# A change to a kernel

A Trainium2 kernel in Tile. Each change is traced through the code before it is run; then its result is given, and at the end why.

## The reference

~~~python
import math
import jax, jax.numpy as jnp
from jax import lax
import numpy as np
D_MODEL = 1024
BATCH = 1
SEQ = 512
DEPTH = 1
PLE_DIM = 256
CHUNK = 128
A_GROUPS = 8
A_GROUP_DIM = D_MODEL // A_GROUPS
A_WIDTH = A_GROUPS * A_GROUP_DIM
B_HEADS = 8
B_QK_DIM = 64
B_V_DIM = 2 * B_QK_DIM
B_QK_WIDTH = B_HEADS * 2 * B_QK_DIM
B_WIDTH = B_HEADS * B_V_DIM
Q_BLOCK = 128
ROPE_THETA = 10000.0
LN_EPS = 1e-5
RMS_EPS = 1e-5
DEEPNORM_ALPHA = (2 * DEPTH) ** 0.25
DEEPNORM_BETA = (8 * DEPTH) ** -0.25
IN_SIZES = (A_WIDTH, A_WIDTH, A_WIDTH, B_QK_WIDTH, B_QK_WIDTH, B_WIDTH, B_WIDTH, D_MODEL, D_MODEL)
IN_WIDTH = sum(IN_SIZES)
IN_OFFSETS = tuple(int(o) for o in np.cumsum(IN_SIZES)[:-1])
B_V_OFFSET = 3 * A_WIDTH + 2 * B_QK_WIDTH
kernel_name = "hybrid_gmlp_diffattn_gated_deepnorm"
def layer_norm(x, g, b):
    xf = x.astype(jnp.float32)
    mu = jnp.mean(xf, axis=-1, keepdims=True)
    xc = xf - mu
    var = jnp.mean(xc * xc, axis=-1, keepdims=True)
    y = xc * lax.rsqrt(var + LN_EPS) * g.astype(jnp.float32) + b.astype(jnp.float32)
    return y.astype(x.dtype)
def rms_norm(x, g):
    xf = x.astype(jnp.float32)
    y = xf * lax.rsqrt(jnp.mean(xf * xf, axis=-1, keepdims=True) + RMS_EPS) * g.astype(jnp.float32)
    return y.astype(x.dtype)
def rope_tables(positions, dim):
    inv_freq = ROPE_THETA ** (-jnp.arange(0, dim, 2, dtype=jnp.float32) / dim)
    ang = positions.astype(jnp.float32)[..., None] * inv_freq
    return jnp.cos(ang), jnp.sin(ang)
def apply_rope(t, cos, sin):
    c = cos[:, :, None, None, :].astype(t.dtype)
    s = sin[:, :, None, None, :].astype(t.dtype)
    t1, t2 = jnp.split(t, 2, axis=-1)
    return jnp.concatenate([t1 * c - t2 * s, t2 * c + t1 * s], axis=-1)
def diff_attention(q, k, v, lam):
    bn, s_len = q.shape[0], q.shape[1]
    nb = s_len // Q_BLOCK
    qb = q.reshape(bn, nb, Q_BLOCK, B_HEADS, 2, B_QK_DIM).transpose(1, 0, 2, 3, 4, 5)
    starts = jnp.arange(nb, dtype=jnp.int32) * Q_BLOCK
    kpos = jnp.arange(s_len, dtype=jnp.int32)
    def block(args):
        qblk, start = args
        qpos = start + jnp.arange(Q_BLOCK, dtype=jnp.int32)
        mask = kpos[None, :] <= qpos[:, None]
        sc = jnp.einsum("bqhmd,bkhmd->bhmqk", qblk, k,
                        preferred_element_type=jnp.float32)
        sc = jnp.where(mask, sc, -jnp.inf)
        pr = jax.nn.softmax(sc, axis=-1)
        a = pr[:, :, 0] - lam * pr[:, :, 1]
        return jnp.einsum("bhqk,bkhd->bqhd", a.astype(v.dtype), v)
    o = lax.map(block, (qb, starts))
    return o.transpose(1, 0, 2, 3, 4).reshape(bn, s_len, B_HEADS, B_V_DIM)
def setup_inputs(seed: int = 0) -> dict:
    key = jax.random.key(seed)
    ks = jax.random.split(key, 24)
    f32 = jnp.float32
    nrm = lambda k, shape, scale: jax.random.normal(k, shape, f32) * scale
    x = nrm(ks[0], (BATCH, SEQ, D_MODEL), 1.0)
    p = nrm(ks[1], (DEPTH, BATCH, SEQ, PLE_DIM), 1.0)
    offset = jax.random.randint(ks[2], (BATCH, 1), 0, 1024, dtype=jnp.int32)
    positions = offset + jnp.arange(SEQ, dtype=jnp.int32)[None, :]
    w_in = nrm(ks[3], (DEPTH, D_MODEL, IN_WIDTH), D_MODEL ** -0.5)
    w_in = w_in.at[:, :, B_V_OFFSET:B_V_OFFSET + B_WIDTH].multiply(DEEPNORM_BETA)
    a_ln_g = 1.0 + nrm(ks[4], (DEPTH, A_WIDTH), 0.05)
    a_ln_b = nrm(ks[5], (DEPTH, A_WIDTH), 0.02)
    a_w_s = nrm(ks[6], (DEPTH, A_GROUPS, CHUNK, CHUNK), CHUNK ** -0.5)
    a_b_s = 1.0 + nrm(ks[7], (DEPTH, A_GROUPS, CHUNK), 0.1)
    b_lam_q1 = nrm(ks[8], (DEPTH, B_QK_DIM), 0.1)
    b_lam_k1 = nrm(ks[9], (DEPTH, B_QK_DIM), 0.1)
    b_lam_q2 = nrm(ks[10], (DEPTH, B_QK_DIM), 0.1)
    b_lam_k2 = nrm(ks[11], (DEPTH, B_QK_DIM), 0.1)
    b_subln_g = 1.0 + nrm(ks[12], (DEPTH, B_V_DIM), 0.05)
    w_branch_a = nrm(ks[13], (DEPTH, A_WIDTH, D_MODEL), A_WIDTH ** -0.5 * DEEPNORM_BETA)
    w_branch_b = nrm(ks[14], (DEPTH, B_WIDTH, D_MODEL), B_WIDTH ** -0.5 * DEEPNORM_BETA)
    w_out = nrm(ks[15], (DEPTH, D_MODEL, D_MODEL), D_MODEL ** -0.5 * DEEPNORM_BETA)
    w_ple = nrm(ks[16], (DEPTH, PLE_DIM, D_MODEL), PLE_DIM ** -0.5 * DEEPNORM_BETA)
    w_ple_gate = nrm(ks[17], (DEPTH, D_MODEL, D_MODEL), D_MODEL ** -0.5)
    ln_g = 1.0 + nrm(ks[18], (DEPTH, D_MODEL), 0.05)
    ln_b = nrm(ks[19], (DEPTH, D_MODEL), 0.02)
    return {"x": x, "p": p, "positions": positions, "w_in": w_in,
            "a_ln_g": a_ln_g, "a_ln_b": a_ln_b, "a_w_s": a_w_s, "a_b_s": a_b_s,
            "b_lam_q1": b_lam_q1, "b_lam_k1": b_lam_k1, "b_lam_q2": b_lam_q2, "b_lam_k2": b_lam_k2,
            "b_subln_g": b_subln_g, "w_branch_a": w_branch_a, "w_branch_b": w_branch_b,
            "w_out": w_out, "w_ple": w_ple, "w_ple_gate": w_ple_gate,
            "ln_g": ln_g, "ln_b": ln_b}
def reference(x, p, positions, w_in, a_ln_g, a_ln_b, a_w_s, a_b_s,
              b_lam_q1, b_lam_k1, b_lam_q2, b_lam_k2, b_subln_g,
              w_branch_a, w_branch_b, w_out, w_ple, w_ple_gate, ln_g, ln_b):
    bn, s_len, _ = x.shape
    n_chunks = s_len // CHUNK
    cos, sin = rope_tables(positions, B_QK_DIM)
    causal_chunk = jnp.tril(jnp.ones((CHUNK, CHUNK), dtype=bool))
    for i in range(DEPTH):
        lam_init = 0.8 - 0.6 * math.exp(-0.3 * i)
        h = x @ w_in[i]
        ua, va, za, qh, kh, vh, zb, ga, gb = jnp.split(h, IN_OFFSETS, axis=-1)
        ua = jax.nn.gelu(ua, approximate=False)
        va = layer_norm(jax.nn.gelu(va, approximate=False), a_ln_g[i], a_ln_b[i])
        vc = va.reshape(bn, n_chunks, CHUNK, A_GROUPS, A_GROUP_DIM)
        ws = jnp.where(causal_chunk, a_w_s[i], 0.0)
        sa = jnp.einsum("gts,bnsgc->bntgc", ws, vc) + a_b_s[i].T[:, :, None]
        ya = ua * sa.reshape(bn, s_len, A_WIDTH) * jax.nn.silu(za)
        q = apply_rope(qh.reshape(bn, s_len, B_HEADS, 2, B_QK_DIM), cos, sin) * (B_QK_DIM ** -0.5)
        k = apply_rope(kh.reshape(bn, s_len, B_HEADS, 2, B_QK_DIM), cos, sin)
        lam = (jnp.exp(jnp.sum(b_lam_q1[i].astype(jnp.float32) * b_lam_k1[i].astype(jnp.float32)))
               - jnp.exp(jnp.sum(b_lam_q2[i].astype(jnp.float32) * b_lam_k2[i].astype(jnp.float32)))
               + lam_init)
        o = diff_attention(q, k, vh.reshape(bn, s_len, B_HEADS, B_V_DIM), lam)
        o = rms_norm(o, b_subln_g[i]) * (1.0 - lam_init)
        yb = o.reshape(bn, s_len, B_WIDTH) * jax.nn.silu(zb)
        merged = jax.nn.sigmoid(ga) * (ya @ w_branch_a[i]) + jax.nn.sigmoid(gb) * (yb @ w_branch_b[i])
        mix_out = merged @ w_out[i]
        ple = jax.nn.sigmoid(x @ w_ple_gate[i]) * (p[i] @ w_ple[i])
        x = layer_norm(DEEPNORM_ALPHA * x + mix_out + ple, ln_g[i], ln_b[i])
    return x
_drawn_inputs = setup_inputs
def setup_inputs(seed=0):
    import zlib
    import numpy as np
    out = dict(_drawn_inputs(seed))
    spreads = {}
    factors = {'a_ln_g': 36.242,
     'a_ln_b': 64.0,
     'a_b_s': 8.0,
     'b_lam_q1': 7.441,
     'b_lam_k1': 24.402,
     'b_lam_q2': 38.399,
     'b_lam_k2': 12.436,
     'b_subln_g': 21.502,
     'ln_b': 2.847}
    for name, (base, spread) in spreads.items():
        noise = np.random.default_rng([zlib.crc32(name.encode()), seed]).standard_normal(out[name].shape)
        drawn = base * np.exp(spread * noise) if base else spread * noise
        out[name] = __import__('jax').numpy.asarray(drawn.astype(out[name].dtype))
    for name, factor in factors.items():
        out[name] = (out[name] * factor).astype(out[name].dtype)
    return out
~~~

## The kernel

This version passes the check below. Parts that the changes do not touch are left out, as marked.

~~~python
import heapq
import math
from contextlib import ExitStack
import numpy as np
import concourse.bass as bass
import concourse.tile as tile
from concourse import mybir
from concourse._compat import with_exitstack
from concourse.masks import make_identity
F32 = mybir.dt.float32
F32R = mybir.dt.float32r
BF16 = mybir.dt.bfloat16
I32 = mybir.dt.int32
AF = mybir.ActivationFunctionType
OP = mybir.AluOpType
AX = mybir.AxisListType
P = 128
D = 1024
T = 512
KT = D // P
NT = T // P
NH = 8
DK = 64
HALF = DK // 2
PLE = 256
ALPHA = 2.0 ** 0.25
LAM_INIT = 0.2
EPS = 1e-5
BIG = 1e30
WARM = 9
GATE = 3
HIGH = (2,)
LOW = (12,)
ROPE = (2, 6, 8, 14, 18, 24)
EARLY = 1
BEGIN = 14
STRETCH = 1.0
PERIOD = (13, 16, 20, 23)
COMBINE = (10, 10, 13, 11)
TURN = (23, 24, 32, 27)
VALUES = (34, 36, 41, 41)
TAIL = (2, 14, 26, 44)
SPLITS = ((4, 7), (13, 16))
SPATIAL = (160, 22)
def two_pi_parts():
    rest, parts = 2.0 * math.pi, []
    for bits in (5, 1, 7, 7):
        e = math.floor(math.log2(rest)) - bits + 1
        q = math.floor(rest / 2.0 ** e) * 2.0 ** e
        parts.append(q)
        rest -= q
    parts.append(float(np.float32(rest)))
    return parts
def feature_units(off, n):
    return [("f", [off + g * P + c for c in range(P)]) for g in range(n)]
def rope_units(off, pair):
    out = []
    for a in range(2):
        cols = []
        for hd in range(2):
            for m in range(2):
                base = off + (2 * pair + hd) * P + m * DK + a * HALF
                cols += list(range(base, base + HALF))
        out.append(("f", cols))
    return out
def token_units(off):
    return [("t", off + c * T, kk) for c in range(2) for kk in range(4)]
UA, VA, ZA, QO, KO, VO, ZB, GA, GB = (i * D for i in range(9))
QUARTERS = {"11": (0, 1), "21": (2, 3), "12": (4, 5), "22": (6, 7)}
CHAINS = (("a", "11"), ("c", "21"), ("a", "12"), ("b", "22"), ("a", "22"), ("b", "12"), ("a", "21"))
def plan():
    units, steps = [], []
    def add(name, w, us):
        for u in us:
            steps.append((name, len(units), "", None))
            units.append((w, u))
    def quad(name, w, us):
        first, last = len(units), {}
        units.extend((w, u) for u in us)
        for chain, quarter in CHAINS:
            for j in range(2):
                steps.append((name, first + QUARTERS[quarter][j], chain, last.get((chain, j))))
                last[chain, j] = len(steps) - 1
    v = token_units(VO)
    for kk in range(4):
        add("v", "in", (v[kk], v[4 + kk]))
    for p in range(4):
        add("k", "in", rope_units(KO, p))
        add("q", "in", rope_units(QO, p))
        add("zb", "in", feature_units(ZB + 2 * p * P, 2))
        if p == 0:
            add("ua", "in", feature_units(UA, EARLY))
    add("ua", "in", feature_units(UA + EARLY * P, KT - EARLY))
    add("za", "in", feature_units(ZA, 8))
    quad("va", "in", token_units(VA))
    quad("ga", "in", token_units(GA))
    quad("gb", "in", token_units(GB))
    quad("pg", "pg", token_units(0))
    add("ple", "ple", [("p", 0), ("p", 1)])
    add("wa", "a", token_units(0))
    add("wb", "b", token_units(0))
    add("out", "out", token_units(0))
    return units, steps
UNITS, STEPS = plan()
FOLLOWS = {step[3]: i for i, step in enumerate(STEPS) if step[3] is not None}
def pack(ws):
    out = np.empty((len(UNITS), P, 1024), np.float32)
    for i, (w, u) in enumerate(UNITS):
        a = ws[w]
        if u[0] == "f":
            cols = u[1]
            if cols[-1] - cols[0] == P - 1:
                s = a[:, cols[0]:cols[0] + P]
            else:
                s = a[:, cols]
            out[i] = s.reshape(KT, P, P).transpose(1, 0, 2).reshape(P, 1024)
        elif u[0] == "t":
            _, c, kk = u
            s = a[2 * kk * P:(2 * kk + 2) * P, c:c + T]
            out[i] = s.reshape(2, P, T).transpose(1, 0, 2).reshape(P, 1024)
        else:
            s = a[:, u[1] * T:(u[1] + 1) * T]
            out[i] = s.reshape(2, P, T).transpose(1, 0, 2).reshape(P, 1024)
    return out
def bcast(ap, n, parts=P):
    return bass.AP(tensor=ap.tensor, offset=ap.offset, ap=[[0, parts], [1, n]])
@with_exitstack
def hybrid_layer(ctx: ExitStack, tc: tile.TileContext, a, out: bass.AP):
    nc = tc.nc
    pe, dve, act, pool, sp = nc.tensor, nc.vector, nc.scalar, nc.gpsimd, nc.sync
    ctx.enter_context(tc.manual_schedule())
    consts = ctx.enter_context(tc.tile_pool(name="consts", bufs=1))
    wraw = ctx.enter_context(tc.tile_pool(name="wraw", bufs=3))
    wsp = ctx.enter_context(tc.tile_pool(name="wsp", bufs=4))
    big = ctx.enter_context(tc.tile_pool(name="big", bufs=1))
    psum = ctx.enter_context(tc.tile_pool(name="psum", bufs=1, space=bass.MemoryType.PSUM))
    dram = ctx.enter_context(tc.tile_pool(name="dram", bufs=1, space=bass.MemoryType.DRAM))
    def pbank(tag, bufs):
        return psum.tile([P, T], F32, tag=tag, name=f"ps_{tag}", bufs=bufs)
    def pp():
        return pbank("pp", 3)
    def main_banks():
        return [pp(), pp(), pp(), pbank("tx", 1)]
    def other_banks():
        return [pbank("sc", 2), pbank("sc", 2), pbank("tr", 1), pbank("po", 1)]
    clock = [0, 0]
    agenda = []
    def later(n, fn, *args):
        clock[1] += 1
        heapq.heappush(agenda, (clock[0] + n, clock[1], fn, args))
    def product(ps, s, m, start, stop, read_within=False):
        pe.matmul(ps, s, m, start=start, stop=stop, skip_group_check=read_within)
        clock[0] += 1
        while agenda and agenda[0][0] <= clock[0]:
            _, _, fn, args = heapq.heappop(agenda)
            fn(*args)
    def flush():
        while agenda:
            _, _, fn, args = heapq.heappop(agenda)
            fn(*args)
    def three(ps, s_h, s_l, m_h, m_l, first, last, read_within=False):
        product(ps, s_h, m_h, first, False, read_within)
        product(ps, s_h, m_l, False, False, read_within)
        product(ps, s_l, m_h, False, last, read_within)
    W = a["w"]
    raw, split = {}, {}
    cursor = [0]
    def cut(h, l, x):
        act.activation(h, x, AF.Copy)
        dve.tensor_tensor(out=l, in0=x, in1=h.bitcast(F32), op=OP.subtract)
    sums = []
    def load(u, pieces=1):
        if u >= len(STEPS) or u in raw or STEPS[u][3] is not None:
            return
        _, unit, chain, _ = STEPS[u]
        if chain == "a":
            if not sums:
                return
            r = sums[0].tile([P, 1024], F32, name="wa", tag="wa", bufs=3)
        else:
            r = wraw.tile([P, 1024], F32, name="wr", tag="wr")
        n = 1024 // pieces
        raw[u] = r
        for j in range(pieces):
            sp.dma_start(out=r[:, j * n:(j + 1) * n], in_=W[unit][:, j * n:(j + 1) * n])
            yield
    def follow(u):
        if u in FOLLOWS:
            raw[FOLLOWS[u]] = raw[u]
            pool.dma_start(out=raw[u], in_=W[STEPS[FOLLOWS[u]][1]], accum_op=OP.add)
    def parts_of(u):
        h = wsp.tile([P, 1024], F32R, name="wh", tag="wh")
        l = wsp.tile([P, 1024], F32R, name="wl", tag="wl")
        split[u] = (h, l)
        return h, l
    def prep(u, pieces=1):
        if u < len(STEPS) and u not in split:
            run(load(u))
            h, l = parts_of(u)
            n = 1024 // pieces
            for j in range(pieces):
                s = slice(j * n, (j + 1) * n)
                cut(h[:, s], l[:, s], raw[u][:, s])
                yield
            follow(u)
    def spread(u, high=HIGH[0], low=LOW[0]):
        if u >= len(STEPS) or u in split:
            return
        h, l = parts_of(u)
        def high_part():
            act.activation(h, raw[u], AF.Copy)
        def low_part():
            dve.tensor_tensor(out=l, in0=raw[u], in1=h.bitcast(F32), op=OP.subtract)
            follow(u)
        later(high, high_part)
        later(low, low_part)
    def next_unit(name):
        u = cursor[0]
        assert STEPS[u][0] == name, (STEPS[u][0], name)
        cursor[0] += 1
        for g in (prep(u), prep(u + 1), prep(u + 2), load(u + 3), load(u + 4), load(u + 5)):
            run(g)
        spread(u + 3)
        return split.pop(u)
    def next_pair(name):
        u = cursor[0]
# ... lines 227 to 232 left out
        def ask(at, v, chains):
            if v < len(STEPS) and STEPS[v][2] in chains:
                later(at, lambda: run(load(v)))
# ... lines 236 to 243 left out
    def run(gen):
        for _ in gen:
            pass
    def feature_group(ps, name, mh, ml):
        h, l = next_unit(name)
        for k in range(KT):
            s = slice(k * P, (k + 1) * P)
            three(ps, h[:, s], l[:, s], mh[:, k, :], ml[:, k, :], k == 0, k == KT - 1)
    def token_chunk(banks, name, sh, sl):
        for k in range(KT):
            if k % 2 == 0:
                h, l = next_unit(name)
            m = slice((k % 2) * T, (k % 2 + 1) * T)
            for t in range(NT):
                ts = slice(t * P, (t + 1) * P)
                three(banks[t], sh[:, k, ts], sl[:, k, ts], h[:, m], l[:, m], k == 0, k == KT - 1)
    zeros = big.tile([P, T], BF16, name="zeros", tag="Y")
# ... lines 261 to 264 left out
    xh = big.tile([P, KT, T], F32R, name="xh", tag="X0")
    xl = big.tile([P, KT, T], F32R, name="xl", tag="X1")
    xr = big.tile([P, KT, T], F32, name="xr", tag="U")
# ... lines 268 to 270 left out
        sp.dma_start(out=xr[:, k, :], in_=a["xT"][k * P:(k + 1) * P, :])
# ... lines 272 to 281 left out
    ident = consts.tile([P, P], F32, name="ident")
    make_identity(nc, ident)
    mask = consts.tile([P, T], F32, name="mask")
# ... lines 285 to 287 left out
    mhalf = consts.tile([P, 8], F32, name="mhalf")
    pool.memset(mhalf, -0.5)
    halfpi = consts.tile([P, 1], F32, name="halfpi")
    pool.memset(halfpi, math.pi / 2)
    cs = consts.tile([P, T], F32, name="cs")
    sn = consts.tile([P, T], F32, name="sn")
    invf = consts.tile([P, 1], F32, name="invf")
    g08 = consts.tile([P, 1], F32, name="g08")
    lamv = consts.tile([P, 4, DK], F32, name="lamv")
    def load_constants():
        sp.dma_start(out=sn.bitcast(I32), in_=bcast(a["pos"], T))
        sp.dma_start(out=invf, in_=a["invf"])
        sp.dma_start(out=g08, in_=a["subln_g"].rearrange("a p -> p a"))
        for i, n in enumerate(("q1", "k1", "q2", "k2")):
            sp.dma_start(out=lamv[:, i, :], in_=bcast(a["lam_" + n], DK))
    yb = big.tile([P, NH, T], F32, name="yb", tag="Y")
    attn = ExitStack()
    ap_ = attn.enter_context(tc.tile_pool(name="attn", bufs=1))
    v = ap_.tile([P, NT, D], F32, name="v")
    def small(shape, name, bufs=6):
        return consts.tile(shape, F32, name=name, tag=name, bufs=bufs)
    def rope_tables():
        ang = ap_.tile([P, T], F32, name="ang", tag="m", bufs=6)
        n = ap_.tile([P, T], F32, name="nn", tag="m", bufs=6)
        magic = 1.5 * 2.0 ** 23
        near = float(np.float32(2 * math.pi))
        def angles():
            dve.tensor_copy(ang, sn.bitcast(I32))
            dve.tensor_scalar(out=ang, in0=ang, scalar1=invf[:, 0:1], scalar2=None, op0=OP.mult)
        def reduce(parts):
            dve.tensor_scalar(out=n, in0=ang, scalar1=1.0 / (2 * math.pi), scalar2=magic,
                              op0=OP.mult, op1=OP.add)
            dve.tensor_scalar(out=n, in0=n, scalar1=magic, scalar2=None, op0=OP.subtract)
            for c in parts:
                dve.scalar_tensor_tensor(out=ang, in0=n, scalar=-c, in1=ang, op0=OP.mult, op1=OP.add)
        def sines():
            pi32 = float(np.float32(math.pi))
            dve.tensor_scalar(out=ang, in0=ang, scalar1=pi32, scalar2=-pi32, op0=OP.min, op1=OP.max)
            dve.scalar_tensor_tensor(out=n, in0=ang, scalar=-1.0, in1=ang, op0=OP.mult, op1=OP.max)
            act.activation(sn, ang, AF.Sin)
            act.activation(cs, n, AF.Sin, bias=halfpi[:, 0:1], scale=-1.0)
# ... lines 329 to 333 left out
    neglam = consts.tile([P, 1], F32, name="neglam")
    def lam():
        d = small([P, 2], "lamd", 1)
        e = small([P, 2], "lame", 1)
        junk = small([P, DK], "junk", 1)
        for i in range(2):
            dve.tensor_tensor(out=junk, in0=lamv[:, 2 * i, :], in1=lamv[:, 2 * i + 1, :], op=OP.mult)
            dve.tensor_reduce(out=d[:, i:i + 1], in_=junk, axis=AX.X, op=OP.add)
        act.activation(e, d, AF.Exp)
        dve.tensor_tensor(out=neglam, in0=e[:, 1:2], in1=e[:, 0:1], op=OP.subtract)
        dve.tensor_scalar(out=neglam, in0=neglam, scalar1=-LAM_INIT, scalar2=None, op0=OP.add)
        dve.tensor_scalar(out=g08, in0=g08, scalar1=1.0 - LAM_INIT, scalar2=None, op0=OP.mult)
    def values_of_x():
        def out_of(c, t, bank):
            act.activation(v[:, t, c * T:(c + 1) * T], bank, AF.Copy)
        banks = (main_banks(), other_banks())
# ... lines 350 to 360 left out
    xsd = dram.tile([2, 8, P, T], F32, name="xsd")
    def quarter(k, t):
        return xr[:, k:k + 2, t * 2 * P:(t + 1) * 2 * P]
    def sums_of_x():
        made = {}
        def piece(kp, j):
# ... lines 367 to 370 left out
            m = ap_.tile([P, 2, 2 * P], F32, name="p0", tag="p0", bufs=3)
            h = ap_.tile([P, 2, 2 * P], F32R, name="p1", tag="p1", bufs=3)
            l = ap_.tile([P, 2, 2 * P], F32R, name="at", tag="at", bufs=2)
            made[j] = m
            dve.tensor_tensor(out=m, in0=x, in1=y, op=op)
            def store(i, part):
                act.dma_start(out=xsd[i, 2 * j + kp], in_=part.rearrange("p a b -> p (a b)").bitcast(F32))
            def high():
                act.activation(h, m, AF.Copy)
                store(0, h)
            def low():
                dve.tensor_tensor(out=l, in0=m, in1=h.bitcast(F32), op=OP.subtract)
                later(5, store, 1, l)
# ... lines 384 to 388 left out
    def rope(name, p):
        A, B = pp(), pp()
        m, parts = [], []
        def turn(bank, table):
            m.append(ap_.tile([P, T], F32, name="m", tag="m", bufs=6))
            dve.tensor_tensor(out=m[-1], in0=bank, in1=table, op=OP.mult)
        def join():
            pool.tensor_tensor(out=m[0], in0=m[0], in1=m[3], op=OP.subtract)
            pool.tensor_tensor(out=m[2], in0=m[2], in1=m[1], op=OP.add)
        def high():
            for j in range(2):
                h = ap_.tile([P, T], F32R, name=f"h{j}", tag=f"h{j}")
                act.activation(h, m[2 * j], AF.Copy)
                parts.append(h)
        def low():
            for j in range(2):
                l = ap_.tile([P, T], F32R, name=f"l{j}", tag=f"l{j}")
                pool.tensor_tensor(out=l, in0=m[2 * j], in1=parts[j].bitcast(F32), op=OP.subtract)
                parts.append(l)
        def stack():
            for hd in range(2):
                s = ap_.tile([P, 2, T], F32R, name=name, tag=name, bufs=3)
# ... lines 411 to 420 left out
        def swap(h):
            s = ap_.tile([P, 2, T], F32R, name="kx", tag="kx", bufs=3)
            stacks["kx", h] = s
            k = stacks["k", h]
            for b in range(2):
                sp.dma_start(out=s[b * DK:(b + 1) * DK, :, :].bitcast(F32),
                             in_=k[(1 - b) * DK:(2 - b) * DK, :, :].bitcast(F32))
# ... lines 428 to 437 left out
    def gate_b(p):
        banks = [pp(), pp()]
        for bank in banks:
            feature_group(bank, "zb", xh, xl)
        def out_of():
            for i, bank in enumerate(banks):
                act.activation(yb[:, 2 * p + i, :], bank, AF.Silu)
        later(GATE, out_of)
    def attention(p, begin, stretch=1.0):
        todo = {}
        def scores(h, i):
            n = (i + 1) * P
            N = max(n, 2 * P)
# ... lines 451 to 456 left out
            pr = [ap_.tile([P, T], F32, name=f"p{m}", tag=f"p{m}", bufs=3) for m in range(2)]
# ... lines 458 to 468 left out
        def combine(h, i):
# ... lines 470 to 476 left out
            dve.tensor_scalar(out=rho, in0=r1, scalar1=st[:, 2:3], scalar2=neglam[:, 0:1],
                              op0=OP.mult, op1=OP.mult)
            dve.reciprocal(out=todo["r0", h][:, i:i + 1], in_=st[:, 2:3])
            dve.scalar_tensor_tensor(out=pr[0][:, :n], in0=pr[1][:, :n], scalar=rho[:, 0:1],
                                     in1=pr[0][:, :n], op0=OP.mult, op1=OP.add)
            todo[h, i] = pr[0]
        def transposes(h, i):
            n = (i + 1) * P
            ad = todo[h, i]
            tr = pbank("tr", 1)
            for j in range(i + 1):
                pe.transpose(tr[:, j * P:(j + 1) * P], ad[:, j * P:(j + 1) * P], ident)
            at = ap_.tile([P, T], F32, name="at", tag="at", bufs=2)
            act.activation(at[:, :n], tr[:, :n], AF.Copy)
            todo[h, i] = at
        def values(h, i):
            at = todo.pop((h, i))
            if i == 0:
                todo["po", h] = pbank("po", 1)
            po = todo["po", h]
            for j in range(i + 1):
                pe.matmul(po[:, i * P:(i + 1) * P], at[:, j * P:(j + 1) * P],
                          v[:, j, h * P:(h + 1) * P], start=j == 0, stop=j == i)
        def squares(h):
            po = todo.pop(("po", h))
            r0 = todo.pop(("r0", h))
            on = ap_.tile([P, NT, P], F32, name="on", tag="on")
            dve.tensor_tensor(out=on, in0=po.rearrange("p (i d) -> p i d", i=NT),
                              in1=r0[:, :, None].to_broadcast([P, NT, P]), op=OP.mult)
            dve.tensor_scalar(out=on, in0=on, scalar1=2.0 ** 64, scalar2=-2.0 ** 64, op0=OP.min, op1=OP.max)
            sq = ap_.tile([P, NT, P], F32, name="sq", tag="at", bufs=2)
            act.activation(sq, on, AF.Square, scale=2.0 ** -8)
            todo["sq", h] = on, sq
        def norm(h):
# ... lines 511 to 514 left out
            dve.tensor_reduce(out=ss, in_=sq, axis=AX.X, op=OP.add)
            dve.tensor_scalar(out=ok, in0=ss, scalar1=2.0 ** 112, scalar2=None, op0=OP.is_lt)
            dve.tensor_scalar(out=ss, in0=ss, scalar1=2.0 ** 112, scalar2=2.0 ** 16 / P,
                              op0=OP.min, op1=OP.mult)
            dve.tensor_scalar(out=ss, in0=ss, scalar1=EPS, scalar2=None, op0=OP.add)
            pool.tensor_tensor(out=f, in0=ss, in1=mhalf[:, :NT], op=OP.pow)
            pool.tensor_tensor(out=f, in0=f, in1=ok, op=OP.mult)
            todo["f", h] = f
        def scale(h):
            on, _ = todo["sq", h]
            f = todo.pop(("f", h))
            pool.tensor_tensor(out=on, in0=on, in1=f[:, :, None].to_broadcast([P, NT, P]), op=OP.mult)
        def turned(h):
            on, _ = todo.pop(("sq", h))
            tr = pbank("tx" if h < NH - 1 else "tr", 1)
            for i in range(NT):
                pe.transpose(tr[:, i * P:(i + 1) * P], on[:, i, :], ident)
            act.activation(on, tr.rearrange("p (i d) -> p i d", i=NT), AF.Copy, scale=g08[:, 0:1])
            z = yb[:, h, :].rearrange("p (i d) -> p i d", i=NT)
            pool.tensor_tensor(out=z, in0=z, in1=on, op=OP.mult)
        at = begin
        for hd in range(2):
# ... lines 537 to 551 left out
    ua = big.tile([P, KT, T], F32, name="ua", tag="U")
    def ua_out(g, bank):
        act.activation(ua[:, g, :], bank, AF.Copy)
    def ua_groups(groups):
        for g in groups:
            bank = pp()
            feature_group(bank, "ua", xh, xl)
            later(2, ua_out, g, bank)
# ... lines 560 to 567 left out
    attention(3, BEGIN, STRETCH)
    ua_groups(range(EARLY, KT))
    def ua_gelu(g):
        act.activation(ua[:, g, :], ua[:, g, :], AF.Gelu)
    def za_groups(groups, tile_of):
        def gate_a(g, bank):
            sz = tile_of()
            act.activation(sz, bank, AF.Silu)
            def times():
                dve.tensor_tensor(out=ua[:, g, :], in0=ua[:, g, :], in1=sz, op=OP.mult)
            later(4, times)
        for g in groups:
            bank = pp()
            feature_group(bank, "za", xh, xl)
            later(2, gate_a, g, bank)
    for g in range(KT):
        later(4 + 2 * g, ua_gelu, g)
    za_groups(range(4), lambda: ap_.tile([P, T], F32, name="sz", tag="m", bufs=6))
    flush()
    attn.close()
    post = ctx.enter_context(tc.tile_pool(name="post", bufs=1))
    sums.append(post)
    def tmp(name):
        return post.tile([P, T], F32, name=name, tag="t", bufs=6)
    xsh = post.tile([P, 4, 4, 2 * P], F32R, name="xsh", tag="P0")
    xsl = post.tile([P, 4, 4, 2 * P], F32R, name="xsl", tag="P1")
    first_of_sums = min(u for u in range(len(STEPS)) if STEPS[u][2])
    for u in range(first_of_sums, first_of_sums + 2):
        run(load(u))
    def load_sum(c):
        for i, part in enumerate((xsh, xsl)):
            sp.dma_start(out=part[:, c].rearrange("p (e a) t -> p e (a t)", e=2).bitcast(F32),
                         in_=xsd[i, 2 * c:2 * c + 2].rearrange("e p t -> p e t"))
    for i, c in enumerate((0, 2, 1, 3)):
        later(30 + 26 * i, load_sum, c)
    va = post.tile([P, NT, D], F32, name="va", tag="V")
    ga_t = post.tile([P, D], F32, name="ga_t", tag="g")
    ba_t = post.tile([P, D], F32, name="ba_t", tag="b")
    aux = post.tile([P, 2, 8, P], F32, name="aux", tag="R")
    wsT, bst = aux[:, 0], aux[:, 1]
    def load_norms():
        pool.dma_start(out=ga_t, in_=bcast(a["a_ln_g"], D))
        pool.dma_start(out=ba_t, in_=bcast(a["a_ln_b"], D))
        pool.dma_start(out=wsT, in_=a["wsT"])
        pool.dma_start(out=bst.rearrange("p g t -> p (g t)"), in_=bcast(a["a_b_s"], D))
        pool.affine_select(out=wsT, in_=wsT, compare_op=OP.is_ge, fill=0.0, base=0,
                           pattern=[[0, 8], [1, P]], channel_multiplier=-1)
    za_groups(range(4, KT), lambda: tmp("sz"))
    def of_x(k0, t0):
        def at(t, k):
            ts = slice(t0 + t * P, t0 + (t + 1) * P)
            return xh[:, k0 + k, ts], xl[:, k0 + k, ts]
        return at
    def of_sum(c):
        def at(t, k):
            ts = slice(t * P, (t + 1) * P)
            return xsh[:, c, k, ts], xsl[:, c, k, ts]
        return at
    X11, X12, X22 = of_x(0, 0), of_x(4, 0), of_x(4, 2 * P)
    XS1, XS2, XN4, XS3 = (of_sum(c) for c in range(4))
    def quad(name, turn, place, done, last=None):
        pair = [pp(), pp()], [pp(), pbank("tx", 1)]
        X, Y = pair if turn else pair[::-1]
        Z = [pbank("sc", 2) for _ in range(2)]
        kept = {}
        def keep(key, bank):
            kept[key] = tmp(key[0])
            act.activation(kept[key], bank, AF.Copy)
        def block(c, t, first, second, op, spare):
            z = place(c, t)
            z = spare if z is None else z
            dve.tensor_tensor(out=z, in0=first, in1=second, op=op)
            later(2, done, c, t, z, z)
        def after1(t):
            keep(("s1", t), Y[t])
        def after2(t):
            s1 = kept.pop(("s1", t))
            block(0, t, X[t], s1, OP.add, s1)
        def after5(t):
            keep(("s5", t), Z[t])
        def after6(t):
            keep(("s2", t), Y[t])
            later(2, block_of_6, t)
        def block_of_6(t):
            s2 = kept.pop(("s2", t))
            block(1, t, Z[t], s2, OP.subtract, s2)
        def after7(t):
            s5 = kept.pop(("s5", t))
            block(1, 2 + t, s5, Y[t], OP.subtract, s5)
        def after4(t):
            z = place(0, 2 + t)
            done(0, 2 + t, tmp("z") if z is None else z, Y[t])
        steps = ((X11, Y, True, after1), (X12, X, True, after2), (XS1, Z, True, after5),
                 (XN4, Z, False, None), (XS2, Y, False, after6), (XS3, Y, False, after7),
                 (X22, Y, False, after4))
        for i, (x, bank, first, after) in enumerate(steps):
            w = next_pair(name)
            if i == 6 and last:
                last()
            for t in range(2):
                for k in range(4):
                    h, l = w[k // 2]
                    m = slice((k % 2) * T, (k % 2 + 1) * T)
                    three(bank[t], *x(t, k), h[:, m], l[:, m], first and k == 0, k == 3, True)
                if after:
                    later(1, after, t)
    def rstd_of(st):
        mv = small([P, 2], "mv")
        dve.bn_aggr(out=mv, in_=st)
        dve.tensor_scalar(out=mv[:, 1:2], in0=mv[:, 1:2], scalar1=EPS, scalar2=None, op0=OP.add)
        rs = small([P, 1], "rs")
        pool.tensor_tensor(out=rs, in0=mv[:, 1:2], in1=mhalf[:, 0:1], op=OP.pow)
        return mv, rs
    def va_done(c, t, z, source):
        act.activation(z, source, AF.Gelu)
    def va_norm(t):
        st = small([P, 2, 6], "vst", 4)
        z = va[:, t, :]
# ... lines 686 to 688 left out
        def centre():
            dve.scalar_tensor_tensor(out=z, in0=z, scalar=mv[:, 0:1], in1=ga_t,
                                     op0=OP.subtract, op1=OP.mult)
        def shift():
            dve.scalar_tensor_tensor(out=z, in0=z, scalar=rs[:, 0:1], in1=ba_t,
                                     op0=OP.mult, op1=OP.add)
        later(12, centre)
        later(24, shift)
    def spatial(g):
        sa = pbank("tr" if g % 2 else "po", 1)
        for t in range(NT):
            pe.matmul(sa[:, t * P:(t + 1) * P], va[:, t, g * P:(g + 1) * P], wsT[:, g, :],
                      start=True, stop=True)
        def gated():
            y = ua[:, g, :]
            y2 = tmp("y")
            dve.tensor_tensor(out=y2.rearrange("p (n t) -> p n t", n=NT),
                              in0=sa.rearrange("p (n t) -> p n t", n=NT),
                              in1=bst[:, None, g, :].to_broadcast([P, NT, P]), op=OP.add)
            dve.tensor_tensor(out=y, in0=y, in1=y2, op=OP.mult)
        later(4, gated)
    quad("va", True, lambda c, t: va[:, t, c * T:(c + 1) * T], va_done)
    load_norms()
    for t in range(NT):
        later(8 + 36 * t, va_norm, t)
    for g in range(KT):
        later(SPATIAL[0] + SPATIAL[1] * g, spatial, g)
    gates = {n: dram.tile([NT, 2, P, T], F32, name=f"gate_{n}") for n in ("ga", "gb")}
    def gate_done(name):
        def done(c, t, z, source):
            act.activation(z, source, AF.Sigmoid)
            sp.dma_start(out=gates[name][t, c], in_=z)
        return done
    quad("ga", False, lambda c, t: None, gate_done("ga"))
    quad("gb", True, lambda c, t: None, gate_done("gb"))
    base = post.tile([P, NT, D], F32, name="base", tag="V")
    ya = []
    def cut_ya(g):
        cut(ya[0][:, g, :], ya[1][:, g, :], ua[:, g, :])
    def begin_ya():
        ya.extend(post.tile([P, KT, T], F32R, name=n, tag=tag) for n, tag in (("yah", "P0"), ("yal", "P1")))
        for g in range(KT):
            later(2 + 6 * g, cut_ya, g)
    phl = post.tile([P, 2, 2, T], F32R, name="phl", tag="R")
    def cut_p():
        for k in range(2):
            pt = tmp("pt")
            sp.dma_start(out=pt, in_=a["pT"][k * P:(k + 1) * P, :])
            later(12, cut, phl[:, 0, k, :], phl[:, 1, k, :], pt)
    later(120, cut_p)
    def pg_done(c, t, z, source):
        act.activation(z, source, AF.Sigmoid)
    quad("pg", False, lambda c, t: base[:, t, c * T:(c + 1) * T], pg_done, begin_ya)
    def embed(c, t, bank):
        z = base[:, t, c * T:(c + 1) * T]
        dve.tensor_tensor(out=z, in0=bank, in1=z, op=OP.mult)
    def residue(c, t):
        z = base[:, t, c * T:(c + 1) * T]
        x = tmp("x")
        sp.dma_start(out=x, in_=a["x"][t * P:(t + 1) * P, c * T:(c + 1) * T])
        later(20, lambda: dve.scalar_tensor_tensor(out=z, in0=x, scalar=ALPHA, in1=z,
                                                   op0=OP.mult, op1=OP.add))
    for c in range(2):
        h, l = next_unit("ple")
        for t in range(NT):
            bank = pp()
            ts = slice(t * P, (t + 1) * P)
            for k in range(2):
                m = slice(k * T, (k + 1) * T)
                three(bank, phl[:, 0, k, ts], phl[:, 1, k, ts], h[:, m], l[:, m], k == 0, k == 1)
            later(1, embed, c, t, bank)
    for i in range(8):
        later(8 + 9 * i, residue, i % 2, i // 2)
    ybh = big.tile([P, KT, T], F32R, name="ybh", tag="X0")
    ybl = big.tile([P, KT, T], F32R, name="ybl", tag="X1")
    lg = post.tile([P, D], F32, name="lg", tag="g")
    lb = post.tile([P, D], F32, name="lb", tag="b")
    pool.dma_start(out=lg, in_=bcast(a["ln_g"], D))
    pool.dma_start(out=lb, in_=bcast(a["ln_b"], D))
    def cut_yb(g):
        cut(ybh[:, g, :], ybl[:, g, :], yb[:, g, :])
    am = big.tile([P, NT, D], F32, name="am", tag="U")
    gate = {}
    def load_gates(name, c):
        for t in range(NT):
            gate[name, c, t] = tmp("gate")
            sp.dma_start(out=gate[name, c, t], in_=gates[name][t, c])
    def am_out(c, t, bank):
        dve.tensor_tensor(out=am[:, t, c * T:(c + 1) * T], in0=bank, in1=gate.pop(("ga", c, t)), op=OP.mult)
    for g in range(KT):
        later(100 + 11 * g, cut_yb, g)
    for c in range(2):
        banks = main_banks() if c else other_banks()
        later(84 if c else 72, load_gates, "ga", c)
        token_chunk(banks, "wa", ya[0], ya[1])
        for t in range(NT):
            later(2 + 4 * t, am_out, c, t, banks[t])
    mh = post.tile([P, KT, T], F32R, name="mh", tag="P0")
    ml = post.tile([P, KT, T], F32R, name="ml", tag="P1")
    def merge(c, t, bank):
        m = gate.pop(("gb", c, t))
        dve.tensor_tensor(out=m, in0=bank, in1=m, op=OP.mult)
        dve.tensor_tensor(out=m, in0=m, in1=am[:, t, c * T:(c + 1) * T], op=OP.add)
        later(12, merge_turn, c, t, m)
    def merge_turn(c, t, m):
        bank = pp() if c else pbank("sc", 2)
        for j in range(4):
            pe.transpose(bank[:, j * P:(j + 1) * P], m[:, j * P:(j + 1) * P], ident)
        at = slice(4 * c, 4 * c + 4), slice(t * P, (t + 1) * P)
        turned = bank.rearrange("p (j t) -> p j t", j=4)
        act.activation(mh[:, at[0], at[1]], turned, AF.Copy)
        dve.tensor_tensor(out=ml[:, at[0], at[1]], in0=turned, in1=mh[:, at[0], at[1]].bitcast(F32),
                          op=OP.subtract)
    for c in range(2):
        banks = main_banks() if c else other_banks()
        later(72, load_gates, "gb", c)
        token_chunk(banks, "wb", ybh, ybl)
        for t in range(NT):
            later(2 + 6 * t, merge, c, t, banks[t])
    zst = [small([P, 2 if t < NT - 1 else 3, 6], "vst", 4) for t in range(NT)]
    def residual(t, piece, n, bank):
        z = base[:, t, piece * n:(piece + 1) * n]
        dve.tensor_tensor(out=z, in0=bank, in1=z, op=OP.add)
        dve.bn_stats(out=zst[t][:, piece if n == T else piece - 1, :], in_=z)
    def last_norm(t, cuts):
        mv, rs = rstd_of(zst[t])
        if t == 0:
            z, nb = base[:, t, :], small([P, 1], "nb", 1)
            dve.scalar_tensor_tensor(out=nb, in0=mv[:, 0:1], scalar=-1.0, in1=rs, op0=OP.mult, op1=OP.mult)
            act.activation(z, z, AF.Identity, bias=nb[:, 0:1], scale=rs[:, 0:1])
            pool.tensor_tensor(out=z, in0=z, in1=lg, op=OP.mult)
            def shift():
                pool.tensor_tensor(out=z, in0=z, in1=lb, op=OP.add)
                sp.dma_start(out=out[t * P:(t + 1) * P, :], in_=z)
            later(26, shift)
            return
        for c in cuts:
            z = base[:, t, c]
            dve.scalar_tensor_tensor(out=z, in0=z, scalar=mv[:, 0:1], in1=lg[:, c],
                                     op0=OP.subtract, op1=OP.mult)
        for c in cuts:
            z = base[:, t, c]
            dve.scalar_tensor_tensor(out=z, in0=z, scalar=rs[:, 0:1], in1=lb[:, c], op0=OP.mult, op1=OP.add)
            sp.dma_start(out=out[t * P:(t + 1) * P, c], in_=z)
    banks = other_banks()
    token_chunk(banks, "out", mh, ml)
    for t in range(NT):
        later(2 + 6 * t, residual, t, 0, T, banks[t])
    units = []
    for t in range(NT):
        ts = slice(t * P, (t + 1) * P)
        n = T if t < NT - 1 else T // 2
        for j in range(T // n):
            bank = pp()
            for k in range(KT):
                if len(units) <= k // 2:
                    units.append(next_unit("out"))
                h, l = units[k // 2]
                m = slice((k % 2) * T + j * n, (k % 2) * T + (j + 1) * n)
                three(bank[:, :n], mh[:, k, ts], ml[:, k, ts], h[:, m], l[:, m], k == 0, k == KT - 1)
            later(1, residual, t, T // n + j, n, bank[:, :n])
        later(1, last_norm, t, [slice(0, D)] if t < NT - 1 else [slice(0, T), slice(T, D)])
    flush()
def kernel(**inputs):
# ... lines 853 to 856 left out
    host = {
        "w": pack({"in": i["w_in"][0], "a": i["w_branch_a"][0], "b": i["w_branch_b"][0],
                   "out": i["w_out"][0], "ple": i["w_ple"][0], "pg": i["w_ple_gate"][0]}),
        "x": i["x"][0],
        "xT": i["x"][0].T,
        "pT": i["p"][0, 0].T,
        "pos": i["positions"],
        "invf": np.tile(inv_freq, 4)[:, None],
        "a_ln_g": i["a_ln_g"],
        "a_ln_b": i["a_ln_b"],
        "wsT": i["a_w_s"][0].transpose(2, 0, 1),
        "a_b_s": i["a_b_s"][0].reshape(1, D),
        "lam_q1": i["b_lam_q1"],
        "lam_k1": i["b_lam_k1"],
# ... lines 871 to 875 left out
    }
    nc = _bacc.Bacc("TRN2", target_bir_lowering=False, num_devices=1)
    arrays, args = {}, {}
    for name, v in host.items():
        arr = np.ascontiguousarray(v)
        arrays[f"in_{name}"] = arr
        args[name] = nc.dram_tensor(f"in_{name}", arr.shape, mybir.dt.from_np(arr.dtype),
                                    kind="ExternalInput").ap()
    out = nc.dram_tensor("out_0", (T, D), F32, kind="ExternalOutput").ap()
# ... lines 885 to 889 left out
~~~

## The check

Each version is built for the chip and then run in the instruction-level simulator with its race detector on. The run must end, and the outputs must be finite and agree with the reference within bounds. A version can fail by a data race, a semaphore race, a deadlock, NaN or inf, wrong values, a read of memory that it has not written, or a refusal by the build. The simulator fills memory that was never written with NaN and refuses most reads of bytes that still belong to an earlier tile. Tile gives a tile its slot at its first write; tiles of one tag take their slots in the order in which the code first writes them, while other ready work may be reordered; a deadlock over slots is found when the kernel is built.

## Change 1, to the kernel above

~~~diff
--- before.py
+++ after.py
@@ -28,7 +28,7 @@
 EPS = 1e-5
 BIG = 1e30
 WARM = 9
-GATE = 3
+GATE = 1
 HIGH = (2,)
 LOW = (12,)
 ROPE = (2, 6, 8, 14, 18, 24)
@@ -41,7 +41,7 @@
 VALUES = (34, 36, 41, 41)
 TAIL = (2, 14, 26, 44)
 SPLITS = ((4, 7), (13, 16))
-SPATIAL = (160, 22)
+SPATIAL = (222, 22)
 def two_pi_parts():
     rest, parts = 2.0 * math.pi, []
     for bits in (5, 1, 7, 7):
@@ -97,8 +97,8 @@
     quad("gb", "in", token_units(GB))
     quad("pg", "pg", token_units(0))
     add("ple", "ple", [("p", 0), ("p", 1)])
+    add("wb", "b", token_units(0))
     add("wa", "a", token_units(0))
-    add("wb", "b", token_units(0))
     add("out", "out", token_units(0))
     return units, steps
 UNITS, STEPS = plan()
@@ -605,13 +605,14 @@
     ba_t = post.tile([P, D], F32, name="ba_t", tag="b")
     aux = post.tile([P, 2, 8, P], F32, name="aux", tag="R")
     wsT, bst = aux[:, 0], aux[:, 1]
-    def load_norms():
-        pool.dma_start(out=ga_t, in_=bcast(a["a_ln_g"], D))
-        pool.dma_start(out=ba_t, in_=bcast(a["a_ln_b"], D))
-        pool.dma_start(out=wsT, in_=a["wsT"])
-        pool.dma_start(out=bst.rearrange("p g t -> p (g t)"), in_=bcast(a["a_b_s"], D))
+    def mask_ws():
         pool.affine_select(out=wsT, in_=wsT, compare_op=OP.is_ge, fill=0.0, base=0,
                            pattern=[[0, 8], [1, P]], channel_multiplier=-1)
+    later(140, sp.dma_start, wsT, a["wsT"])
+    later(164, sp.dma_start, ga_t, bcast(a["a_ln_g"], D))
+    later(188, sp.dma_start, ba_t, bcast(a["a_ln_b"], D))
+    later(212, sp.dma_start, bst.rearrange("p g t -> p (g t)"), bcast(a["a_b_s"], D))
+    later(240, mask_ws)
     za_groups(range(4, KT), lambda: tmp("sz"))
     def of_x(k0, t0):
         def at(t, k):
@@ -708,12 +709,11 @@
             dve.tensor_tensor(out=y, in0=y, in1=y2, op=OP.mult)
         later(4, gated)
     quad("va", True, lambda c, t: va[:, t, c * T:(c + 1) * T], va_done)
-    load_norms()
     for t in range(NT):
-        later(8 + 36 * t, va_norm, t)
+        later(8 + 54 * t, va_norm, t)
     for g in range(KT):
         later(SPATIAL[0] + SPATIAL[1] * g, spatial, g)
-    gates = {n: dram.tile([NT, 2, P, T], F32, name=f"gate_{n}") for n in ("ga", "gb")}
+    gates = {n: dram.tile([NT, 2, P, T], F32, name=f"gate_{n}") for n in ("ga", "gb", "pg")}
     def gate_done(name):
         def done(c, t, z, source):
             act.activation(z, source, AF.Sigmoid)
@@ -721,74 +721,76 @@
         return done
     quad("ga", False, lambda c, t: None, gate_done("ga"))
     quad("gb", True, lambda c, t: None, gate_done("gb"))
-    base = post.tile([P, NT, D], F32, name="base", tag="V")
     ya = []
     def cut_ya(g):
         cut(ya[0][:, g, :], ya[1][:, g, :], ua[:, g, :])
     def begin_ya():
         ya.extend(post.tile([P, KT, T], F32R, name=n, tag=tag) for n, tag in (("yah", "P0"), ("yal", "P1")))
-        for g in range(KT):
-            later(2 + 6 * g, cut_ya, g)
-    phl = post.tile([P, 2, 2, T], F32R, name="phl", tag="R")
-    def cut_p():
+    phl = []
+    def load_p():
+        phl.append(post.tile([P, 2, 2, T], F32R, name="phl", tag="R"))
         for k in range(2):
             pt = tmp("pt")
             sp.dma_start(out=pt, in_=a["pT"][k * P:(k + 1) * P, :])
-            later(12, cut, phl[:, 0, k, :], phl[:, 1, k, :], pt)
-    later(120, cut_p)
-    def pg_done(c, t, z, source):
-        act.activation(z, source, AF.Sigmoid)
-    quad("pg", False, lambda c, t: base[:, t, c * T:(c + 1) * T], pg_done, begin_ya)
+            later(16 + 4 * k, cut, phl[0][:, 0, k, :], phl[0][:, 1, k, :], pt)
+    later(110, load_p)
+    quad("pg", False, lambda c, t: None, gate_done("pg"), begin_ya)
+    base = post.tile([P, NT, D], F32, name="base", tag="V")
+    gate = {}
+    def load_gate(name, c, t):
+        gate[name, c, t] = tmp("gate")
+        sp.dma_start(out=gate[name, c, t], in_=gates[name][t, c])
     def embed(c, t, bank):
-        z = base[:, t, c * T:(c + 1) * T]
-        dve.tensor_tensor(out=z, in0=bank, in1=z, op=OP.mult)
+        dve.tensor_tensor(out=base[:, t, c * T:(c + 1) * T], in0=bank, in1=gate.pop(("pg", c, t)), op=OP.mult)
     def residue(c, t):
         z = base[:, t, c * T:(c + 1) * T]
         x = tmp("x")
         sp.dma_start(out=x, in_=a["x"][t * P:(t + 1) * P, c * T:(c + 1) * T])
         later(20, lambda: dve.scalar_tensor_tensor(out=z, in0=x, scalar=ALPHA, in1=z,
                                                    op0=OP.mult, op1=OP.add))
+    ybh = big.tile([P, KT, T], F32R, name="ybh", tag="X0")
+    ybl = big.tile([P, KT, T], F32R, name="ybl", tag="X1")
+    def cut_yb(g):
+        cut(ybh[:, g, :], ybl[:, g, :], yb[:, g, :])
+    banks = other_banks(), main_banks()
+    for t in range(NT):
+        load_gate("pg", 0, t)
+    for g in range(KT):
+        later(4 + 8 * g, cut_yb, g)
     for c in range(2):
         h, l = next_unit("ple")
         for t in range(NT):
-            bank = pp()
             ts = slice(t * P, (t + 1) * P)
             for k in range(2):
                 m = slice(k * T, (k + 1) * T)
-                three(bank, phl[:, 0, k, ts], phl[:, 1, k, ts], h[:, m], l[:, m], k == 0, k == 1)
-            later(1, embed, c, t, bank)
-    for i in range(8):
-        later(8 + 9 * i, residue, i % 2, i // 2)
-    ybh = big.tile([P, KT, T], F32R, name="ybh", tag="X0")
-    ybl = big.tile([P, KT, T], F32R, name="ybl", tag="X1")
+                three(banks[c][t], phl[0][:, 0, k, ts], phl[0][:, 1, k, ts], h[:, m], l[:, m], k == 0, k == 1)
+            later(1, embed, c, t, banks[c][t])
+            if c == 0:
+                later(4, load_gate, "pg", 1, t)
     lg = post.tile([P, D], F32, name="lg", tag="g")
     lb = post.tile([P, D], F32, name="lb", tag="b")
     pool.dma_start(out=lg, in_=bcast(a["ln_g"], D))
     pool.dma_start(out=lb, in_=bcast(a["ln_b"], D))
-    def cut_yb(g):
-        cut(ybh[:, g, :], ybl[:, g, :], yb[:, g, :])
-    am = big.tile([P, NT, D], F32, name="am", tag="U")
-    gate = {}
-    def load_gates(name, c):
-        for t in range(NT):
-            gate[name, c, t] = tmp("gate")
-            sp.dma_start(out=gate[name, c, t], in_=gates[name][t, c])
-    def am_out(c, t, bank):
-        dve.tensor_tensor(out=am[:, t, c * T:(c + 1) * T], in0=bank, in1=gate.pop(("ga", c, t)), op=OP.mult)
+    mb = big.tile([P, NT, D], F32, name="mb", tag="Y")
+    def mb_out(c, t, bank):
+        dve.tensor_tensor(out=mb[:, t, c * T:(c + 1) * T], in0=bank, in1=gate.pop(("gb", c, t)), op=OP.mult)
     for g in range(KT):
-        later(100 + 11 * g, cut_yb, g)
+        later(100 + 11 * g, cut_ya, g)
+    for i in range(8):
+        later(48 + 16 * i, residue, i % 2, i // 2)
     for c in range(2):
         banks = main_banks() if c else other_banks()
-        later(84 if c else 72, load_gates, "ga", c)
-        token_chunk(banks, "wa", ya[0], ya[1])
         for t in range(NT):
-            later(2 + 4 * t, am_out, c, t, banks[t])
-    mh = post.tile([P, KT, T], F32R, name="mh", tag="P0")
-    ml = post.tile([P, KT, T], F32R, name="ml", tag="P1")
+            later(64 + 6 * t, load_gate, "gb", c, t)
+        token_chunk(banks, "wb", ybh, ybl)
+        for t in range(NT):
+            later(2 + 4 * t, mb_out, c, t, banks[t])
+    mh = big.tile([P, KT, T], F32R, name="mh", tag="X0")
+    ml = big.tile([P, KT, T], F32R, name="ml", tag="X1")
     def merge(c, t, bank):
-        m = gate.pop(("gb", c, t))
+        m = gate.pop(("ga", c, t))
         dve.tensor_tensor(out=m, in0=bank, in1=m, op=OP.mult)
-        dve.tensor_tensor(out=m, in0=m, in1=am[:, t, c * T:(c + 1) * T], op=OP.add)
+        dve.tensor_tensor(out=m, in0=m, in1=mb[:, t, c * T:(c + 1) * T], op=OP.add)
         later(12, merge_turn, c, t, m)
     def merge_turn(c, t, m):
         bank = pp() if c else pbank("sc", 2)
@@ -801,8 +803,9 @@
                           op=OP.subtract)
     for c in range(2):
         banks = main_banks() if c else other_banks()
-        later(72, load_gates, "gb", c)
-        token_chunk(banks, "wb", ybh, ybl)
+        for t in range(NT):
+            later(64 + 6 * t, load_gate, "ga", c, t)
+        token_chunk(banks, "wa", ya[0], ya[1])
         for t in range(NT):
             later(2 + 6 * t, merge, c, t, banks[t])
     zst = [small([P, 2 if t < NT - 1 else 3, 6], "vst", 4) for t in range(NT)]
~~~

### Trace

1. Hunks in diff order.
- `GATE` 3→1: timing of the Silu that evacuates the `zb` banks (tag `pp`) into `yb`.
- `SPATIAL` base 160→222: timing of the spatial matmuls into tags `tr`/`po`.
- `plan()`: the `wb` units now precede `wa`.
- `load_norms` is replaced by four delayed `sp` DMAs and `mask_ws` (tags `g`, `b`, `R`).
- `va_norm` spacing 36→54; `gates` gains DRAM tile `pg`.
- `base` (tag `V`) is made after the `pg` quad; `phl` is made inside `load_p`; the `pg` quad now goes through `gate_done("pg")` to DRAM.
- `load_gate` reloads single gates into tag `t`; `embed` reads them; ple uses `other_banks`/`main_banks`.
- `ybh`/`ybl` are cut during ple; `cut_ya` moves to the first branch product; `mb` (tag `Y`) replaces `am` (tag `U`); `mh`/`ml` move from `P0`/`P1` to `X0`/`X1`.
- The branch order becomes `wb`, then `wa`.

2. GATE. `later(GATE, out_of)` is registered after both `feature_group` calls, so the emission follows all products of both banks. Tile orders the Silu after those matmuls. Closed by that position.

3. Unit order. `next_unit` asserts `STEPS[u][0] == name`. The plan gives ple, wb, wa, out; the body calls `next_unit("ple")`, `token_chunk(banks, "wb", ...)`, `token_chunk(banks, "wa", ...)`, then `"out"`. The names agree.

4. Is `wsT` written before its mask and its readers? The five entries are registered before `za_groups(range(4, KT), ...)`. Those groups are 4×8×3 = 96 products and the va quad is 7×2×4×3 = 168, together 264. The DMAs fall at 140, 164, 188, 212 and the mask at 240, all before the va quad ends. Spatial begins at 264+222 = 486. `centre` first runs at 264+8+12 plus any delay in the omitted lines, after 164. Positional `dma_start(out, in)` is a legal form. The masking stays on Pool, in SBUF.

5. Does the wider `va_norm` spacing still finish before spatial? The last call is at 8+162 = 170 and its shift, by the printed `later(24, shift)`, is at about 194 (lines 686 to 688 of `va_norm` are left out). Spatial starts at 222. Its last is 222+154 = 376 and `gated` is 380, inside `gb` (336 to 504). Thus `va` and `aux` are finished with before `base` and `phl` need `V` and `R`: `load_p` fires at 504+110. Tile's releases then cover the slots.

6. Does every store to `gates["pg"]` precede its reload? Stores come from `gate_done`: `act.activation(z, source, AF.Sigmoid)` and `sp.dma_start(out=gates[name][t, c], in_=z)`. Inside `quad`, `done` is reached only through `later`. The last step (i = 6) uses `after4`, which calls `done(0, 2 + t, ...)`.
- First trip, t = 0: twelve products, then `later(1, after4, 0)`. It fires at the first product of t = 1, so `gates["pg"][2, 0]` is stored during the quad.
- Last trip, t = 1: twelve products, then `later(1, after4, 1)`. The loop and the quad end there. The entry is due at clock+1 and only `product` or `flush` pops the agenda.

So when `quad("pg", ...)` returns, the store of `gates["pg"][3, 0]` has not been emitted. Is there a product between the return and the reload?

7. Following the code after the return: `base = post.tile(...)`, `gate = {}`, several definitions, the `ybh`/`ybl` tiles, and `banks = other_banks(), main_banks()`. None calls `product` or `flush`. Then comes at once:
`for t in range(NT): load_gate("pg", 0, t)`, with `sp.dma_start(out=gate[name, c, t], in_=gates[name][t, c])`.
- t = 0: reads `[0, 0]`, stored through `after2(0)` and `block` in step 2. Written.
- t = 1: reads `[1, 0]`, stored from `after2(1)`. Written.
- t = 2: reads `[2, 0]`, stored from `after4(0)`. Written.
- t = 3: reads `[3, 0]`, whose only writer is the pending `after4(1)`. Not written.

The first ple product comes later and only then emits the Sigmoid and the store.

8. Could Tile turn this into a wait for the later store? Dependencies come from the history of accesses as traced: at the load no earlier write covers `[3, 0]`, so there is no read-after-write. The later store is a write after this read and waits for it. Both are also on the `sp` queue, load first. Each `dram.tile` in `gates` is separate, and no other code writes this region of `pg`. The bytes are therefore never written when loaded.

9. What the load delivers: 128×512 fp32 elements of never-written DRAM go to `gate["pg", 0, 3]`. `embed(0, 3, bank)` multiplies the ple product by them into `base[:, 3, 0:512]`; `residue` and `residual` add to that, and `last_norm(3)` spreads it over the row through `bn_stats`. NaN fill would make output rows 384 to 511 NaN. The primary fault is the read itself.

10. Are the c = 1 reloads equally early? They are `later(4, load_gate, "pg", 1, t)` within ple. `after7(1)` fires at the first product of step i = 6, and its `done(1, 3)` two products on, so all c = 1 stores precede. Only `[3, 0]` is affected. The `ga`/`gb` gates reload much later, after other products.

11. Can tag `t` (6 slots) deadlock before that? At the reload the order of allocations is z of (0, 2), four gates, then z of (0, 3): six live. The s5 and s2 tiles before them depend only on emitted quad work and stores. The c = 1 gates each follow an embed that frees one. In the wb chunk four `gb` gates at 64 to 82 plus residues 16 apart, each held 20, give at most six. No cycle appears.

12. Remaining tags. `ybh` in `X0` follows `xh`, last read by pg's X22; `mh` follows `ybh`, last read in wb c = 1, and the first `merge_turn` is in wa. `mb` in `Y` follows `yb`, whose `cut_yb` calls are at 4 to 60 products, before `mb_out`. `cut_ya` runs at 100 to 177 of wb's 192 products, before wa reads `ya`; `P0`'s `xsh` has its last read in step XS3, before `begin_ya`'s first write. ple's `banks[1][3]` in `tx` reuses pg's Y[1], whose reader `after4(1)` is emitted at ple's first product, before the c = 1 matmuls. These close.

13. Weighing: the early load of `gates["pg"][3, 0]` is certain on every schedule, since program order itself places the load before the only store. The forecast is failure by a read of never-written memory; if that read is not itself flagged, NaN in the last 128 output rows would be the consequence.

Verdict before the run: it reads memory that it has not written, or goes out of bounds (chance of passing: 3 in 100).

### Result

The version produced NaN or inf.

~~~text
NonfiniteError: gate_pg_3509 has 65536 nan elements, 100%
~~~

## Trying a fix

Steps 6, 7 and 9 found this fault. The message's `gate_pg` is the DRAM tile, and 65536 = 128 × 512 is one slice, `[3, 0]`, wholly NaN. A repair must emit the reload after pending `after4(1)`; delaying the four loads keeps the prefetch.

~~~diff
--- before.py
+++ after.py
@@ -755,5 +755,5 @@
     banks = other_banks(), main_banks()
     for t in range(NT):
-        load_gate("pg", 0, t)
+        later(2, load_gate, "pg", 0, t)
     for g in range(KT):
         later(4 + 8 * g, cut_yb, g)
~~~

`after4(1)` fires at ple's first product and emits its Sigmoid and store at once; the four loads follow at the second, so Tile sees a read after a write. `embed(0, 0)` pops at product 7, after its load. Tag `t` now takes z of (0, 2), z of (0, 3), then four gates: six slots. The c = 1 gates start at product 10, after the first embed. A wrong value hidden behind the NaN is the remaining, smaller risk. Chance of passing: 92 in 100.

The patched version passed the check.

The pass confirms that emitting the four c = 0 reloads behind `after4(1)` removes the NaN, and no second fault showed; the patched version was not run on a chip. The patch cures the fault, since the load of `[3, 0]` now has an earlier store to wait for. It gives up emitting the reloads ahead of ple's first products. By the code, `later(1, ...)` would also do, because equal dues leave the agenda in queueing order.

## Why change 1 failed

Deciding rule, from the code: program order is the order in which the Python emits, and only `product` or `flush` pops the agenda. A load emitted before its only store gives Tile no earlier write to wait for.

Before the change, `pg_done` wrote the Sigmoid into `base` in place, and `embed` ran from the agenda after ple products, so `after4(1)` came first.

A chip would be harmed: the load precedes the only store, so it takes stale DRAM (not run).

The trace in hindsight. The forecast was right about the fault; the verdict called it an unwritten read, and the run reported the same read as NaN in `gate_pg`. Steps 6 to 8 decided it.

Step 5 is false: "inside `gb` (336 to 504)". Counted from the end of va, gb spans 168 to 336 and pg 336 to 504, so 376 and 380 fall in pg. "`load_p` fires at 504+110" is also false: it fires at 336+110 = 446, still after 380.

Step 12 is false: "reuses pg's Y[1]". With turn False, `tx` is X[1], read by `after2(1)`; Y[1] is a `pp` bank, and it too is read in time.

Step 1 is loose where it says that `ybh`/`ybl` are cut during ple: ple has 48 products, so the `cut_yb` entries at 52 and 60 fall in wb, still before wb reads those parts.

Step 5 leaned on omitted `va_norm` lines and said so.

To carry over. When a change sends a result through DRAM and reloads it at once, check that the last deferred store has already been emitted: a `later` entry from the final product stays pending at least until the next product or `flush`.
